# A change to a kernel

A Trainium2 kernel in raw Bass. Each change is traced through the code before it is run; then its result is given, and at the end why.

## The inputs

From the reference program:

~~~python
D_MODEL = 1024
BATCH = 1
SEQ = 256
DEPTH = 2
CONV_WIDTH = D_MODEL
CONV_K = 3
POOL_WIDTH = D_MODEL
POOL_GROUPS = 4
POOL_WINDOWS = (2, 4, 8, 16)
N_HEADS = 16
N_KV_HEADS = 4
HEAD_DIM = D_MODEL // N_HEADS
WINDOW = 128
BLOCK = 128
N_BUCKETS = 32
MAX_DISTANCE = 128
N_BRANCHES = 3
D_FF = -(-8 * D_MODEL // (3 * 256)) * 256
EPS = 1e-6
NEG_INF = -1e30
Q_WIDTH = N_HEADS * HEAD_DIM
KV_WIDTH = N_KV_HEADS * HEAD_DIM
IN_SIZES = (CONV_WIDTH, CONV_WIDTH, CONV_WIDTH, POOL_WIDTH, Q_WIDTH, KV_WIDTH, KV_WIDTH,
            D_MODEL, D_MODEL, D_MODEL)
IN_TOTAL = sum(IN_SIZES)
DEPTH_2 = 1
HG_HEADS = 4
HG_HD = 128
HG_WIDTH = HG_HEADS * HG_HD
HG_CHUNK = 64
NSA_HEADS = 8
NSA_KV_HEADS = 2
NSA_HD = 64
NSA_GROUP = NSA_HEADS // NSA_KV_HEADS
NSA_WIDTH = NSA_HEADS * NSA_HD
NSA_KV_WIDTH = NSA_KV_HEADS * NSA_HD
N_BRANCH = 3
CMP_BLOCK = 32
CMP_STRIDE = 16
CMP_HIDDEN = 256
SLC_BLOCK = 64
SLC_TOPK = 16
SLC_Q_CHUNK = 64
WIN = 512
WIN_Q_BLOCK = 128
ROPE_DIM = NSA_HD // 4
def setup_inputs(seed=0):
    out = dict(first_inputs(seed))
    for name, value in second_inputs(seed + 1).items():
        if name != "x":
            out[name + "_2"] = value
    return out
def setup_inputs(seed=0):
    import zlib
    import numpy as np
    out = dict(_drawn_inputs(seed))
    spreads = {}
    factors = {'pool_scale': 4.122,
     'attn_sink': 27.697,
     'g_ffn': 2.9,
     'g_final': 2.683,
     'norm1_g_2': 6.708,
     'hg_norm_g_2': 21.408,
     'q_norm_g_2': 91.269,
     'k_norm_g_2': 29.9,
     'pe_cmp_2': 200.0,
     'norm2_g_2': 19.899,
     'conv_b_2': 20.029}
    for name, (base, spread) in spreads.items():
        noise = np.random.default_rng([zlib.crc32(name.encode()), seed]).standard_normal(out[name].shape)
        drawn = base * np.exp(spread * noise) if base else spread * noise
        out[name] = __import__('jax').numpy.asarray(drawn.astype(out[name].dtype))
    for name, factor in factors.items():
        out[name] = (out[name] * factor).astype(out[name].dtype)
    return out
~~~

## The kernel

This version passes the check below. Parts that the changes do not touch are left out, as marked.

~~~python
from contextlib import ExitStack
import math
import numpy as np
import concourse.bass as bass
from concourse import mybir
F32 = mybir.dt.float32
F32R = mybir.dt.float32r
I32 = mybir.dt.int32
ALU = mybir.AluOpType
ACT = mybir.ActivationFunctionType
AX = mybir.AxisListType
P = 128
T = 256
NT = T // P
D = 1024
KT = D // P
L = 2
H1, KV1, HD = 16, 4, 64
PAIRS1 = H1 // 2
# ... lines 20 to 25 left out
FJ = FF // T
HELD = 2
EPS = 1e-6
# ... lines 29 to 35 stand in the diff
PI_LOW = 3.1415925
HG = 4
H2 = 8
NCMP = (T - 32) // 16 + 1
# ... lines 40 to 42 left out
PW = T + 2 * PADW
# ... lines 44 to 61 left out
assert all(len(steps) == ATT_STEPS for steps in ATT_LAYER)
# ... lines 63 to 65 left out
assert len(ADA_AT) == ADA_L
# ... lines 67 to 119 left out
    at, out = 0, {}
# ... lines 121 to 124 left out
PARAMS, NPARAM = columns(
    [("layer", L * 48), ("b_ada", 48), ("norm1", 8), ("norm2", 8),
     ("lb", 2 * HG), ("g_cols", 4), ("pe", 32), ("w_cmp2k", 256), ("w_cmp2v", 128),
     ("conv_w2", 132), ("conv_b2", 44), ("w_ng", KT * 24)])
# ... lines 129 to 132 left out
def kernel_body(nc, x_in, stream, ada, params, consts, masks, positions, rel_bias,
                      onehot, inv_count, sink, bias_rows, rows_in, c_in, norm_rows, out):
    with ExitStack() as ctx:
        def sb(name, shape, dt=F32):
            return ctx.enter_context(nc.sbuf_tensor(name, shape, dt))
        def sem(name):
            return ctx.enter_context(nc.semaphore(name))
# ... lines 140 to 154 left out
        prm = sb("prm", [P, NPARAM])
# ... lines 156 to 162 left out
        rel_bias_sb = sb("rel_bias_sb", [33, H1])
# ... lines 164 to 199 left out
        S1 = one(2, 2, T)
# ... lines 201 to 203 left out
        pads = one(3, 2 * PW)
# ... lines 205 to 215 left out
        def q_heads(j, odd):
            a = 4 * j % (H1 // 2) + odd
            return (q_first if j < 2 else q_last), slice(HD * odd, HD * (odd + 1)), \
                slice(HD * (1 - odd), HD * (2 - odd)), slice(a, a + 3, 2)
        onehot_sb = ao_first.rearrange("p a b -> p (a b)")[0:33, 0:512]
# ... lines 221 to 263 left out
        ang, turns, sinT, cosT = (two(NT, 8) for _ in range(4))
        q_ss, q_std, q_rec = (two(NT, NQ) for _ in range(3))
        k_ss, k_std, k_rec = (two(NT, NK) for _ in range(3))
        ho_ss, ho_dev, ho_rec = (two(NT, HG) for _ in range(3))
# ... lines 268 to 272 left out
        junk = arena[:, 0:KT * T].rearrange("p (a t) -> p a t", a=4)
        gate_sum, up_sum = S1[:, 1], stage
        conv_sum = arena[:, 8 * HG * T + 6 * T:8 * HG * T + 10 * T].rearrange("p (a b c) -> p a b c", a=2, b=2)
        moved = arena[:, D:D + 2 * T].rearrange("p (a t) -> p a t", a=2)
        junk2 = arena[:, 6 * KT * T:7 * KT * T].rearrange("p (a t) -> p a t", a=4)
        moved_tile = arena[:, 6144:6144 + NT * D].rearrange("p (n k t) -> p n k t", n=NT, k=KT)
# ... lines 279 to 288 left out
        bank = [psum[:, i, :] for i in range(8)]
        mod_dram = nc.dram_tensor("mod_rows", (2, D), F32, kind="Internal").ap()
        bias_dram = nc.dram_tensor("bias_by_distance", (H1 * SHIFTS * (SKEW + 1),), F32, kind="Internal").ap()
# ... lines 292 to 305 left out
        def prmc(name, a=0, n=None):
            at, w = PARAMS[name]
            return prm[:, at + a:at + (w if n is None else a + n)]
        def cc(name, a=0, n=None):
            at, w = CONSTS[name]
            return cst[:, at + a:at + (w if n is None else a + n)]
# ... lines 312 to 320 stand in the diff
                prmc("layer", 48 * l + 24, 24)
        w_loaded = [sem(f"w_loaded{i}") for i in range(RING)]
        small_loaded = sem("small_loaded")
        tables_in = sem("tables_in")
        bias_loaded = sem("bias_loaded")
        x_loaded = [sem("x_loaded0"), sem("x_loaded1")]
        block2_loaded = sem("block2_loaded")
        first_loaded = sem("first_loaded")
        first_tables = sem("first_tables")
        ada_loaded = [sem("ada_loaded0"), sem("ada_loaded1")]
        bias_psum = sem("bias_psum")
        bias_sb = sem("bias_sb")
        bias_out = sem("bias_out")
        bias_in = [sem(f"bias_in{g}") for g in range(H1 // BIAS_HEADS)]
# ... lines 335 to 339 left out
        x_ready = sem("x_ready")
# ... lines 341 to 345 left out
        h_ready = sem("h_ready")
# ... lines 347 to 497 left out
        def _(sp):
            w_, n_ = first_widths()
            sp.dma_start(x[:, 0, :], x_in[0:P, :]).then_inc(x_loaded[0], 16)
            sp.dma_start(ring[:, 0, 0:CHUNK // 2], stream[0][:, 0:CHUNK // 2]).then_inc(first_loaded, 16)
            sp.dma_start(x[:, 1, :], x_in[P:T, :]).then_inc(x_loaded[1], 16)
# ... lines 503 to 510 stand in the diff
            for dst, src in ((sinks[:, :], sink.partition_broadcast(P)),
                             (invc[:, :], inv_count.partition_broadcast(P))):
                sp.dma_start(dst, src).then_inc(small_loaded, 16)
            looped = AT[L, "c1v", 1] // RING * RING
            with sp.Fori(1, looped // RING) as it:
                for s in range(RING):
                    src = stream[it * RING + s]
                    sp.wait_ge(wl_ready, it * (2 * RING) + 2 * (s + 1 - RING))
                    sp.dma_start(ring[:, s, :], src).then_inc(w_loaded[s], 16)
            for g in range(looped, NCHUNKS):
                sp.wait_ge(wl_ready, 2 * (g - RING + 1))
                if STREAM[g - RING] in UNSPLIT:
                    sp.wait_ge(cmp_used, UNSPLIT.index(STREAM[g - RING]) // 2 + 1)
                sp.dma_start(ring[:, g % RING, :], stream[g]).then_inc(w_loaded[g % RING], 16)
            for i, q in enumerate(QUARTERS["rows"]):
                sp.wait_ge(out_ready, i + 1)
                sp.dma_start(out[q[0] * P:(q[0] + 1) * P, q[1] * 2 * T:(q[1] + 1) * 2 * T], x_quarter(q)) \
                    .then_inc(out_done, 16)
# ... lines 529 to 534 stand in the diff
                           by_distance.unsqueeze(1).broadcast_to([H1, SHIFTS, SKEW])).then_inc(bias_out, 16)
            pool.wait_ge(bias_out, 16)
            def bias_group(g):
# ... lines 538 to 553 left out
            for dst, src in ((rows_sb[:, :], rows_in.partition_broadcast(P)), (pair_mask[:, :], masks)):
                pool.dma_start(dst, src).then_inc(block2_loaded, 16)
# ... lines 556 to 568 left out
            pool.wait_ge(x_ready, 8 * L + 4)
# ... lines 570 to 580 left out
            for i in range(2):
                pool.wait_ge(*((x_scaled, NT) if i == 0 else (x_ready, 24)))
                pool.dma_start(gain[:, :], mod_dram[i].partition_broadcast(P)).then_inc(row_loaded, 16)
        @block.tensor
        def _(pe):
            def chunk(x, w, part):
                return split_of(x)[:, part, :].rearrange("p (k n) -> p k n", n=w)
# ... lines 588 to 591 left out
            def turn_tile(n, i, banks):
                for kt in range(KT):
                    if kt % 4 == 0:
                        pe.wait_ge(xs_ready, 4 * n + 2 * i + kt // 4 + 1)
                    mm = pe.transpose(bank[banks[kt // 4]][:, kt % 4 * P:(kt % 4 + 1) * P], xs[:, i, kt * P:(kt + 1) * P], ident)
                    if kt % 4 == 3:
                        mm.then_inc(tile_turned, 1)
# ... lines 599 to 606 stand in the diff
                    mm.then_inc(x_turned, 1)
            def product(out_, a, b, first, last):
                pe.matmul(out_, a[0], b[0], start=first, stop=False)
                pe.matmul(out_, a[0], b[1], start=False, stop=False)
                return pe.matmul(out_, a[1], b[0], start=False, stop=last)
            def project(b, c, rhs, ready={}, at=0, kts=KT, parts=(0, 1)):
                w = [chunk(c, T, part) for part in range(2)]
                to, cols = ([a(m) for m in range(2)] for a in (lambda m: bank[b][:, m * T:(m + 1) * T],
                                                               lambda m: slice(m * P, (m + 1) * P)))
                for m in parts:
                    for k in range(kts):
                        if m == parts[0] and k % 4 == 0:
                            high_wait(c, 1 if kts < KT else k // 4)
                        if m == parts[0] and k in ready:
                            pe.wait_ge(*ready[k])
                        for part in range(2):
                            pe.matmul(to[m], w[0][:, at + k, cols[m]], rhs[:, part, at + k, :],
                                      start=m == parts[0] and k + part == 0, stop=False)
                for m in parts:
                    for k in range(kts):
                        if m == parts[0] and k % 4 == 0:
                            split_wait(c, 1 if kts < KT else k // 4)
                        mm = pe.matmul(to[m], w[1][:, at + k, cols[m]], rhs[:, 0, at + k, :],
                                       start=False, stop=m == parts[-1] and k == kts - 1)
                return mm
            def project_both(b, c, parts=(0, 1), ready={}):
                w = [chunk(c, T, part) for part in range(2)]
                for m in parts:
                    for k in range(KT):
                        if m == 0 and k % 4 == 0:
                            high_wait(c, k // 4)
                        if m == 0 and k in ready:
                            pe.wait_ge(*ready[k])
                        pe.matmul(bank[b + m].rearrange("p (a t) -> p a t", a=2), w[0][:, k, m * P:(m + 1) * P], h[:, :, k, :],
                                  start=k == 0, stop=False)
                for m in parts:
                    for k in range(KT):
                        if m == 0 and k % 4 == 0:
                            split_wait(c, k // 4)
                        mm = pe.matmul(bank[b + m][:, T:2 * T], w[1][:, k, m * P:(m + 1) * P], h[:, 0, k, :],
                                       start=False, stop=k == KT - 1)
                return mm
            def tile_highs(b, c, i, half):
# ... lines 650 to 652 left out
                for m in range(2):
                    to = bank[b + m].rearrange("p (a t) -> p a t", a=2)[:, :, i * P:(i + 1) * P]
                    for k in range(4 * half, 4 * half + 4):
                        pe.matmul(to, w[:, k, m * P:(m + 1) * P], h[:, :, k, i * P:(i + 1) * P],
                                  start=i + k == 0, stop=False)
            def tile_lows(b, c, at, last):
                w = chunk(c, T, 1)
                for m in range(2):
                    for k in range(KT):
                        if m == 0 and k % 4 == 0:
                            split_wait(c, k // 4)
                        mm = pe.matmul(bank[b + m][:, T + at.start:T + at.stop], w[:, k, m * P:(m + 1) * P], h[:, 0, k, at],
                                       start=False, stop=last and k == KT - 1)
                return mm
            def project_rows(c, lhs, half, banks, ready={}, parts=(0, 1), ks=range(4)):
                k0 = 4 * half
                w = [chunk(c, 2 * T, part) for part in range(2)]
                for i in parts:
                    at = slice(i * P, (i + 1) * P)
                    for k in ks:
                        if i == parts[0] and k % 2 == 0:
                            high_wait(c, k // 2)
                        if i == parts[0] and k0 + k in ready:
                            pe.wait_ge(*ready[k0 + k])
                        for part in range(2):
                            pe.matmul(bank[banks[i]], lhs[:, part, k0 + k, at], w[0][:, k, :],
                                      start=k0 + k + part == 0, stop=False)
                for i in parts:
                    at = slice(i * P, (i + 1) * P)
                    for k in ks:
                        if i == parts[0] and k % 2 == 0:
                            split_wait(c, k // 2)
                        mm = pe.matmul(bank[banks[i]], lhs[:, 0, k0 + k, at], w[1][:, k, :],
                                       start=False, stop=k0 + k == KT - 1)
                return mm
            def pairs_of(semaphore, base):
                return {2 * j: (semaphore, base + j + 1) for j in range(KT // 2)}
            def project_tokens(b, c, parts=(0, 1), kts=range(KT), ready={}, weights=(0, 1)):
                w = [chunk(c, T, part) for part in range(2)]
                for m in parts:
                    to, at = bank[b][:, m * T:(m + 1) * T], slice(m * P, (m + 1) * P)
                    for k in kts if 0 in weights else ():
                        if m == parts[0] and k % 4 == 0:
                            high_wait(c, k // 4)
                        if (m, k) in ready:
                            pe.wait_ge(*ready[m, k])
                        for part in range(2):
                            pe.matmul(to, h[:, part, k, at], w[0][:, k, :], start=k + part == 0, stop=False)
                    for k in kts if 1 in weights else ():
                        if m == parts[0] and k % 4 == 0:
                            split_wait(c, k // 4)
                        mm = pe.matmul(to, h[:, 0, k, at], w[1][:, k, :], start=False, stop=k == KT - 1)
                return mm if 1 in weights else None
            def tile_rows(t):
                return {(i, 4 * a): (tile_ready, 4 * t + 2 * i + a + 1) for i in range(NT) for a in range(2)}
            def down(c, j, parts=(0, 1), ks=range(2), halves_=range(2), weights=(0, 1)):
                w = [chunk(c, D, part) for part in range(2)]
                def each(which, last):
                    for i in parts:
                        at = slice(i * P, (i + 1) * P)
                        for k in ks:
# ... lines 714 to 716 left out
                            for n in halves_:
                                cols = slice(n * 2 * T, (n + 1) * 2 * T)
                                for part in range(1 if which else 2):
                                    mm = pe.matmul(bank[4 + 2 * i + n], feed[:, part, place, at], w[which][:, k, cols],
                                                   start=j + k + part + which == 0, stop=last and j == FJ - 1 and k == 1)
                    return mm
                for which in weights:
                    mm = each(which, which == 1)
                return mm
            def two_token_jobs(names, bs, t, turned):
                (l, first), (_, second) = names
                rows_in_ = tile_rows(t)
                project_tokens(bs[0], (l, *first), (0,), ready=rows_in_)
                project_tokens(bs[1], (l, *second), (0,), range(4))
                turn_tile(t + 1, 1, turned)
                project_tokens(bs[1], (l, *second), (0,), range(4, KT))
                project_tokens(bs[0], (l, *first), (1,), ready=rows_in_).then_inc(job_done, 1)
                project_tokens(bs[1], (l, *second), (1,)).then_inc(job_done, 1)
# ... lines 735 to 739 left out
            for l in range(L):
                def scores(i):
# ... lines 742 to 746 left out
                    for hh in range(2):
                        head = 2 * p + hh
                        q_ = (q_first if head < H1 // 2 else q_last)[:, head % (H1 // 2), n * P:(n + 1) * P]
                        for part in range(2):
                            mm = pe.matmul(bank[4 + hh][:, 0:T], q_, k_pair[:, part, p // 2, :],
                                           start=part == 0, stop=part == 1)
                    mm.then_inc(s_done, 1)
                def turn(i):
# ... lines 755 to 759 left out
                    for hh in range(2):
                        for s in range(2):
                            mm = pe.transpose(bank[6][:, (2 * hh + s) * P:(2 * hh + s + 1) * P],
                                              S1[:, i % 2, hh, s * P:(s + 1) * P], ident)
                    mm.then_inc(pt_done, 1)
                def values(p):
# ... lines 766 to 768 left out
                    for hh in range(2):
                        for s in range(2):
                            mm = pe.matmul(bank[7][hh * HD:(hh + 1) * HD, 0:T],
                                           v1[:, s, p // 2 * HD:(p // 2 + 1) * HD], PT[:, hh, s, :],
# ... lines 773 to 781 stand in the diff
                    if name == "wo" and j % 2 == 0:
                        pe.wait_ge(*release(("wt", j + 1), l))
                    elif name in ("gate", "up"):
# ... lines 785 to 789 left out
                    if name == "kd":
                        if j == 0:
                            pe.wait_ge(act_evac, l * len(ACT_JOBS) + act_count(("k", 0)))
# ... lines 793 to 803 stand in the diff
                        if j == 0:
                            pe.wait_ge(yin_ready, l * 4 + 4)
                        mm = project(b, c, feed)
                    elif name == "wp":
                        pe.wait_ge(pm_ready, l * 4 + j + 1)
                        mm = project(b, c, feed, at=2 * j, kts=2)
# ... lines 810 to 873 left out
            def level(i):
# ... lines 875 to 881 left out
                for hd in range(HG):
                    for m in range(1 if last else 2):
                        tile = slice(m * P, (m + 1) * P)
                        if i == 0:
                            to, k_, q_ = bank[6 + hd // 2][:, (hd % 2 * 2 + m) * P:(hd % 2 * 2 + m + 1) * P], hk, hq[:, hd, tile]
                        else:
                            late = slice(hd * P, (hd + 1) * P) if last else slice((2 * hd + m) * P // 2, (2 * hd + m + 1) * P // 2)
                            to, k_, q_ = bank[6 + i % 2][:, late], hkh, hq_late[:, i % 2, late]
                        mm = pe.matmul(to, k_[:, hd, tile], q_, start=True, stop=True)
                mm.then_inc(level_done, 1)
            def rows(name, j, lhs, half, banks, ready={}, parts=(0, 1), ks=range(4)):
# ... lines 893 to 984 left out
            def scores2(q):
# ... lines 986 to 989 left out
                n, _, ps = unit2(2 * q)
# ... lines 991 to 1010 left out
            def values2(q):
                n, _, ps = unit2(2 * q)
# ... lines 1013 to 1170 left out
            for a in range(2):
                down(last, FJ - 1, (0,), halves_=(a,), weights=(0,))
            for a in range(2):
                down(last, FJ - 1, (0,), halves_=(a,), weights=(1,)).then_inc(down_used, 1)
            for a in range(2):
                down(last, FJ - 1, (1,), halves_=(a,)).then_inc(down_used, 1)
        @block.scalar
        def _(act):
            w_, n_ = first_widths()
            act.dma_start(cst[:, 0:w_], consts[:, 0:w_]).then_inc(first_tables, 16)
            act.dma_start(prm[:, 0:n_], params[:, 0:n_]).then_inc(first_tables, 16)
            def split_high(x, halves_=(0, 1)):
                if 0 in halves_:
                    act.wait_ge(*loaded(x))
                    if x in BEFORE:
                        act.wait_ge(*chunk_read(BEFORE[x]))
                if x == (0, "v", 0):
# ... lines 1188 to 1194 left out
            def square(k, order, i):
                q = QUARTERS[order][i]
                act.wait_ge(x_ready, 4 * k + i + 1)
                act.activation(junk[:, i], x_quarter(q), ACT.Square, accum_out=sum_sq[:, q[0], q[1]:q[1] + 1]) \
                    .then_inc(sq_ready, 1)
            def deviation(k, i):
                act.wait_ge(var_ready, 2 * k + i + 1)
                act.activation(dev[:, i:i + 1], var[:, i:i + 1], ACT.Sqrt, bias=eps_col, scale=1.0 / D).then_inc(std_ready, 1)
            def load_sqrt():
                act.activation(warm[:, 0:1], eps_col, ACT.Sqrt)
# ... lines 1205 to 1213 stand in the diff
                                             ACT.Copy, scale=g[:, kt:kt + 1])
                    ins.then_inc(t_high, 1)
            def tile_high_(t, i, banks):
# ... lines 1217 to 1220 left out
            def tile_moved(t, i, a, banks, g, shift):
                act.wait_ge(tile_turned, 4 * t + 2 * i + a + 1)
                for kt in range(4 * a, 4 * a + 4):
                    ins = act.activation(moved_tile[:, i, kt, :], bank[banks[a]][:, kt % 4 * P:(kt % 4 + 1) * P], ACT.Identity,
                                         bias=shift[:, kt:kt + 1], scale=g[:, kt:kt + 1])
                ins.then_inc(kt_moved, 1)
            act.wait_ge(x_ready, 4)
            def halves(b):
                return bank[b].rearrange("p (a b) -> p a b", a=2)
            for l in range(L):
                g_mix, g_ffn, _, _ = layer_params(l)
                if l == 0:
                    load_sqrt()
                    first_square(0)
                    deviation(0, 0)
# ... lines 1236 to 1246 stand in the diff
                    for hh in range(2):
                        act.activation(S1[:, i % 2, hh, :], S1[:, i % 2, hh, :], ACT.Exp, scale=-1.0,
                                       bias=nm[:, i % 2, hh:hh + 1], accum_out=rs[:, i % 2, hh:hh + 1])
# ... lines 1250 to 1260 left out
                for k, (name, j) in enumerate(LAYER_JOBS):
                    if name == "gate" and 2 <= j <= FJ - HELD:
                        next_high((l, "down", j - 2))
                    src = halves(k % 4)
# ... lines 1265 to 1271 left out
                    elif name in ("gate", "up") and j >= 1:
# ... lines 1273 to 1275 left out
                        if name == "gate":
                            next_high((l, name, j))
                            act.wait_ge(*release((name, j), l))
                            src = gate_sum
                    if (name, j) in GATES:
# ... lines 1281 to 1283 left out
                        act.activation(sig[:, i % 4], src, ACT.Tanh, scale=0.5) \
                            .then_inc(sig_ready if name == "gate" else act_evac, 1)
                    elif name == "q":
                        for odd in range(2):
                            q_, own, _, heads = q_heads(j, odd)
                            e = act.copy(q_[own, heads, :], src[own])
                        e.then_inc(q_high, 1)
                    elif name == "k":
                        for i in range(NT):
                            e = act.copy(k_twice[:, i], src[:, i, :].rearrange("p (h d) -> p h d", h=KV1).unsqueeze(2)
                                         .broadcast_to([P, KV1, 2, HD]))
                        e.then_inc(act_evac, 1)
                    elif name == "kd":
                        act.copy(k_pair[:, 0, 2 * j:2 * j + 2, :], src).then_inc(kd_high, 1)
                    elif name == "v":
# ... lines 1299 to 1305 stand in the diff
                            act.wait_ge(dve_evac, l * len(DVE_JOBS) + dve_count(("x", j - 1)))
                        act.copy(stage, src).then_inc(act_evac, 1)
                    elif name == "u":
                        if j >= 1:
                            act.wait_ge(pm_ready, l * 4 + j)
                        act.copy(padded[:, :, PADW:PADW + T], src).then_inc(act_evac, 1)
# ... lines 1312 to 1316 left out
                    if name == "wo" and j == 2:
                        square(2 * l + 1, "columns", 2)
                        deviation(2 * l + 1, 0)
# ... lines 1320 to 1322 left out
                        deviation(2 * l + 1, 1)
# ... lines 1324 to 1347 left out
                if l + 1 < L:
                    square(2 * l + 2, "rows", 0)
                    square(2 * l + 2, "rows", 1)
                    deviation(2 * l + 2, 0)
# ... lines 1352 to 1355 left out
                    deviation(2 * l + 2, 1)
# ... lines 1357 to 1398 left out
            def forget(j, b):
                job_wait("hf", j)
                pairs = slice(2 * j, 2 * j + 2)
                act.activation(hsig[:, pairs, :], halves(b), ACT.Sigmoid)
                act.activation(hk[:, pairs, :], halves(b), ACT.Sigmoid, scale=-1.0).then_inc(act_evac, 1)
            def queries(j, b):
                job_wait("hq", j)
                pairs = slice(2 * j, 2 * j + 2)
# ... lines 1407 to 1414 left out
            def hidden_gate(kv):
# ... lines 1416 to 1418 left out
                act.activation(hidg[:, kv], hidg[:, kv], ACT.Copy, scale=0.5, bias=0.5).then_inc(hid_sig, 1)
# ... lines 1420 to 1464 left out
            def keys_out():
                act.wait_ge(qk_turned, 2)
                for i in range(NT):
                    src, at = bank[2 + i].rearrange("p (a t) -> p a t", a=4), slice(i * P, (i + 1) * P)
# ... lines 1469 to 1622 left out
            deviation(5, 0)
# ... lines 1624 to 1627 left out
            deviation(5, 1)
# ... lines 1629 to 1657 left out
        def _(dve):
# ... lines 1659 to 1677 left out
            def split_value(dst, at, value):
                link(dve.tensor_copy(dst[:, 0, at], value))
                return low(dst[:, 1, at], value, dst[:, 0, at])
            dve.memset(eps_col, EPS).then_inc(x_ready, 1)
            dve.memset(padded, 0.0).then_inc(x_ready, 1)
            dve.memset(small[:, 57:58], 0.0).then_inc(x_ready, 1)
            dve.memset(small[:, 58:59], 0.0).then_inc(x_ready, 1)
            dve.wait_ge(x_ready, 4)
# ... lines 1686 to 1691 left out
            def first_square(i):
                dve.wait_ge(x_loaded[i], 16)
                link(dve.scalar_tensor_tensor(junk[:, 2 * i + 1], x[:, i, 2 * T:D], 1.0, x[:, i, 2 * T:D], ALU.mult, ALU.mult,
                                              accum_out=sum_sq[:, i, 1:2]))
            def first_variance(i):
                dve.wait_ge(sq_ready, 2 * i + 2)
# ... lines 1698 to 1708 stand in the diff
                        h[:, 0, kt, at].bitcast(F32), op1=ALU.subtract).then_inc(h_ready, 1)
            def scaled_tile(k, i):
                inverse(k, i)
                dve.wait_ge(gain_in, 16 * k)
                for a in range(2):
                    part = slice(a * 2 * T, (a + 1) * 2 * T)
                    stt(xs[:, i, part], x[:, i, part], inv_dev[:, i:i + 1], gain[:, part], op1=ALU.mult).then_inc(xs_ready, 1)
# ... lines 1716 to 1722 left out
            def add_quarter(q, b, scale=1.0):
                stt(x_quarter(q), bank[b], scale, x_quarter(q)).then_inc(x_ready, 1)
            for l in range(L):
                g_mix, g_ffn, p_scale, conv_w = layer_params(l)
                sink_sb = sinks[:, l * H1:(l + 1) * H1]
                if l == 0:
# ... lines 1729 to 1741 stand in the diff
                    u = i % 2
                    dve.wait_ge(s_done, l * UNITS1 + i + 1)
                    if i >= 2:
# ... lines 1745 to 1752 left out
                    for hh in range(2):
                        ins = dve.tensor_tensor_reduce(
                            S1[:, u, hh, :], bank[4 + hh][:, 0:T], bias_t[:, 2 * p + hh, k0:k0 + T], -HD ** -0.5,
                            minus_sinks[:, l * H1 + 2 * p + hh:l * H1 + 2 * p + hh + 1], ALU.add, ALU.min, nm[:, u, hh:hh + 1])
# ... lines 1757 to 1759 left out
                def softmax_out(i):
# ... lines 1761 to 1764 left out
                    for hh in range(2):
                        ins = dve.tensor_scalar(S1[:, u, hh, :], S1[:, u, hh, :], rd[:, u, hh:hh + 1], None, ALU.mult)
                    ins.then_inc(p_ready, 1)
                for k, (name, j) in enumerate(LAYER_JOBS):
# ... lines 1769 to 1772 left out
                    src = halves(k % 4)
# ... lines 1774 to 1782 left out
                    if name == "q":
                        dve.wait_ge(q_high, l * 4 + j + 1)
                        for odd in range(2):
                            q_, own, other, heads = q_heads(j, odd)
                            ins = low(q_[other, heads, :], src[own], q_[own, heads, :])
                        ins.then_inc(dve_evac, 1)
                    elif name == "kd":
                        dve.wait_ge(kd_high, l * 2 + j + 1)
                        low(k_pair[:, 1, pair, :], src, k_pair[:, 0, pair, :]).then_inc(dve_evac, 1)
                    if (name, j) == ("x", 0):
                        link(dve.memset(upad, 0.0))
                    if name == "x":
                        dve.wait_ge(act_evac, l * len(ACT_JOBS) + act_count(("c", j)))
                        dve.tensor_tensor(upad[:, :, 1:1 + T], src, stage, ALU.mult).then_inc(dve_evac, 1)
# ... lines 1797 to 1807 left out
                    elif name == "b":
                        if j >= 1:
                            dve.wait_ge(yin_ready, l * 4 + j)
                        dve.tensor_tensor(tmp, src, y1, ALU.mult).then_inc(dve_evac, 1)
# ... lines 1812 to 1835 left out
                    elif name == "wa":
                        i = GATES.index(("ga", j))
                        dve.wait_ge(act_evac, l * len(ACT_JOBS) + act_count(("ga", j)))
                        gated(merged[:, pair, :], sig[:, i % 4], src).then_inc(dve_evac, 1)
                    elif name == "wp":
                        i = GATES.index(("gp", j))
                        dve.wait_ge(act_evac, l * len(ACT_JOBS) + act_count(("gp", j)))
                        gated(tmp, sig[:, i % 4], src).then_inc(dve_evac, 1)
# ... lines 1844 to 1853 left out
                    elif name == "wt":
                        i = GATES.index(("gt", j))
                        dve.wait_ge(act_evac, l * len(ACT_JOBS) + act_count(("gt", j)))
                        gated(tmp, sig[:, i % 4], src).then_inc(dve_evac, 1)
# ... lines 1858 to 1881 left out
                    elif (name, j) == ("gate", 0):
                        dve.wait_ge(sig_ready, l * FJ + j + 1)
                        i = GATES.index((name, j))
                        gated(tmp, sig[:, i % 4], src).then_inc(dve_evac, 1)
# ... lines 1886 to 1889 left out
                    elif name == "up":
                        dve.wait_ge(dve_evac, l * len(DVE_JOBS) + dve_count(("gate", j)))
                        if j == 0:
                            stt(tmp, tmp, 0.5, src, op1=ALU.mult).then_inc(tok_ready, 1)
                            dve.wait_ge(tok_turned, l + 1)
                            split_value(feed, slice(0, 2), src).then_inc(act_ready, 1)
# ... lines 1896 to 1960 left out
            def final_in(i, a):
# ... lines 1962 to 1964 left out
                dve.wait_ge(x_ready, 16 + 2 * i + a + 1)
                dve.tensor_tensor(xs[:, i, a * 2 * T:(a + 1) * 2 * T], x_quarter(q), gain[:, a * 2 * T:(a + 1) * 2 * T],
                                  ALU.mult).then_inc(xg_ready, 1)
            def final_out(i):
# ... lines 1969 to 1982 left out
                for a in range(2):
                    part = slice(a * 2 * T, (a + 1) * 2 * T)
                    dve.tensor_scalar(xs[:, i, part], xs[:, i, part], inv2[:, one_], None, ALU.mult).then_inc(xs_ready, 1)
            def final_x(i):
                for a in range(2):
                    part = slice(a * 2 * T, (a + 1) * 2 * T)
                    ins = stt(x[:, i, part], x[:, i, part], inv_dev[:, i:i + 1], gain[:, part], op1=ALU.mult)
                ins.then_inc(x_scaled, 1)
            def final_moved(i, a):
                dve.wait_ge(tile_turned, 4 * (2 * L - 1) + 2 * i + a + 1)
                for k in range(4):
                    kt = 4 * a + k
# ... lines 1995 to 1997 left out
            def tile_split(n, i, a):
                if n == 1 or i == a:
                    dve.wait_ge(kt_moved, 2 * n + (i if n == 0 else 2 * i + a) + 1)
                kts, at = slice(4 * a, 4 * a + 4), slice(i * P, (i + 1) * P)
                value = moved_tile[:, i, kts, :]
                link(dve.tensor_copy(h[:, 0, kts, at], value))
                low(h[:, 1, kts, at], value, h[:, 0, kts, at]).then_inc(kt_ready, 1)
# ... lines 2005 to 2072 left out
            def level_blocks(i):
                pairs = blocks_of(hcum, i)
                return pairs, pairs[:, :, 0, 2 ** (i - 1) - 1:2 ** (i - 1)].broadcast_to([P, HG * T // 2 ** i, 2 ** (i - 1)])
            def key_exponent(i):
                pairs, block_end = level_blocks(i)
# ... lines 2078 to 2081 left out
                dve.tensor_tensor(blocks_of(hF, i)[:, :, 0, :], block_end, pairs[:, :, 0, :], ALU.subtract).then_inc(hdiff, 1)
# ... lines 2083 to 2089 left out
            def running_sum(i):
                pairs, block_end = level_blocks(i)
                dve.wait_ge(hexp_q, i)
                dve.wait_ge(hdiff, i)
                dve.tensor_tensor(pairs[:, :, 1, :], pairs[:, :, 1, :], block_end, ALU.add).then_inc(hcum_ready, 1)
# ... lines 2095 to 2119 left out
            def rope(at, count):
# ... lines 2121 to 2127 left out
                for b, op in ((0, ALU.subtract), (1, ALU.add)):
                    part = y[:, :, heads, 8 * b:8 * b + 8]
# ... lines 2130 to 2144 left out
            def hidden_value(kv):
# ... lines 2146 to 2150 left out
                for m in range(2):
                    src, gate = (a[:, m, :].rearrange("p (g n) -> p g n", g=2).unsqueeze(2).broadcast_to([P, 2, 4, NCMP])
# ... lines 2153 to 2155 left out
            def compressed_in():
                dve.wait_ge(cmp_scored, 1)
                src = bank[3][:, 0:NT * 8 * NCMP].rearrange("p (n j g c) -> p n g j c", n=NT, j=4, g=2)
# ... lines 2159 to 2372 left out
            def out_in(i, a, ready):
                dve.wait_ge(*ready)
                q, b = (i, a), 4 + 2 * a + i
                link(dve.tensor_tensor(bank[b], bank[b], gain[:, a * 2 * T:(a + 1) * 2 * T], ALU.mult))
                dve.tensor_tensor(x_quarter(q), x_quarter(q), bank[b], ALU.add).then_inc(x_ready, 1)
            def out_scaled(i):
                inverse(5, i)
                for a in range(2):
                    part = slice(a * 2 * T, (a + 1) * 2 * T)
                    dve.tensor_scalar(xs[:, i, part], x[:, i, part], inv_dev[:, i:i + 1], None, ALU.mult).then_inc(xs_ready, 1)
# ... lines 2383 to 2450 left out
def shape_constants():
    c = np.zeros((P, NCONST), np.float32)
    def put(name, a):
        at, w = CONSTS[name]
# ... lines 2455 to 2473 left out
    onehot = np.zeros((33, 512), np.float32)
    onehot[t5_bucket(rel), np.arange(512)] = 1.0
    onehot[32] = np.abs(rel) > WINDOW
# ... lines 2477 to 2482 left out
    return dict(consts=c, masks=masks, onehot=onehot, inv_count=(np.float32(1.0) / ends).reshape(-1),
                bias_rows=np.full((1, H1), NEG, np.float32))
# ... lines 2485 to 2494 left out
        parts = {"b": by_columns(w, 0, D), "c": by_columns(w, D, D), "x": by_columns(w, 2 * D, D),
                 "u": by_columns(w, 3 * D, D), "q": by_columns(w, 4 * D, D), "k": by_columns(w, 5 * D, T),
                 "v": by_columns(w, 5 * D + T, T), "ga": by_columns(w, 5 * D + 2 * T, D),
                 "gp": by_columns(w, 6 * D + 2 * T, D), "gt": by_columns(w, 7 * D + 2 * T, D),
                 "wa": by_columns(a["w_a_out"][l], 0, D), "wt": by_columns(a["w_attn_out"][l], 0, D),
                 "wo": by_quarters(a["w_o"][l]),
# ... lines 2501 to 2515 left out
    parts = {"hq": by_columns(w, 0, 512), "hf": by_columns(w, 512, 512), "hi": by_halves((1024, 512)),
             "hg": by_halves((1536, 512)), "nq": by_halves(*[(2048 + (h // 2 + h % 2 * 4) * HD, HD) for h in range(H2)]),
             "kk": by_halves((2560, P), (2816, P), (3072, P), (2688, P)),
             "vv": side((2944, P), (3200, P)),
             "c1k": by_rows_cmp(a["w_cmp1_2"][0, 0]), "c1v": by_rows_cmp(a["w_cmp1_2"][0, 1]),
             "out": [quarters[i] for i in (0, 2, 1, 3)], "fa": by_columns(a["w_up_2"][0], 0, FF),
# ... lines 2522 to 2528 left out
def lay_out_params(a):
    out = np.empty((P, NPARAM), np.float32)
    def put(name, v, at=0):
        c, _ = PARAMS[name]
# ... lines 2533 to 2577 left out
~~~

## The check

Each version is built for the chip and then run in the instruction-level simulator with its race detector on. The run must end, and the outputs must be finite and agree with the reference within bounds. A version can fail by a data race, a semaphore race, a deadlock, NaN or inf, wrong values, a read of memory that it has not written, or a refusal by the build. The simulator fills memory that was never written with NaN and refuses most reads of bytes that still belong to an earlier tile.

## Change 1, to the kernel above

~~~diff
--- before.py
+++ after.py
@@ -29,7 +29,7 @@
 NEG = -1e30
 CHUNK = 2048
 RING = 4
-FIRST_BANK = ((2, 3, 4, 5), (6, 7, 2, 3))
+FIRST_BANK = ((2, 3, 4, 5), (6, 2, 3, 4))
 F_MIN = 2.0 ** -63
 ROUND = 1.5 * 2.0 ** 23
 TWO_PI = (6.28125, float(np.float32(1.934051513671875e-3)), 2 * math.pi - 6.28125 - 1.934051513671875e-3)
@@ -312,9 +312,8 @@
         ident = cc("ident")
         def first_widths():
             at_, w_ = CONSTS["ident"]
-            n_ = L * 48
-            assert PARAMS["layer"] == (0, n_) and at_ == 0
-            return w_, n_
+            assert PARAMS["layer"] == (0, L * 48) and at_ == 0
+            return w_, P
         inv_diag = xs[:, :, 0:P]
         def layer_params(l):
             return prmc("layer", 48 * l, 8), prmc("layer", 48 * l + 8, 8), prmc("layer", 48 * l + 16, 8), \
@@ -503,8 +502,6 @@
             sp.dma_start(ring[:, 0, CHUNK // 2:CHUNK], stream[0][:, CHUNK // 2:CHUNK]).then_inc(w_loaded[0], 16)
             for s in (1, 2):
                 sp.dma_start(ring[:, s, :], stream[s]).then_inc(w_loaded[s], 16)
-            for dst, src in ((rel_bias_sb[0:32, :], rel_bias), (rel_bias_sb[32:33, :], bias_rows), (onehot_sb, onehot)):
-                sp.dma_start(dst, src).then_inc(bias_loaded, 16)
             sp.dma_start(ring[:, 3, :], stream[3]).then_inc(w_loaded[3], 16)
             sp.dma_start(cst[:, w_:NCONST], consts[:, w_:NCONST]).then_inc(tables_in, 16)
             sp.dma_start(prm[:, n_:NPARAM], params[:, n_:NPARAM]).then_inc(tables_in, 16)
@@ -529,6 +526,9 @@
             sp.wait_ge(out_done, 64)
         @block.gpsimd
         def _(pool):
+            pool.wait_ge(x_loaded[0], 16)
+            for dst, src in ((rel_bias_sb[0:32, :], rel_bias), (rel_bias_sb[32:33, :], bias_rows), (onehot_sb, onehot)):
+                pool.dma_start(dst, src).then_inc(bias_loaded, 16)
             pool.wait_ge(bias_sb, 1)
             by_distance = S1.rearrange("p u h s -> p (u h s)")[0:H1, 0:SKEW]
             pool.dma_start(bias_dram.rearrange("(h q n) -> h q n", h=H1, q=SHIFTS)[:, :, 0:SKEW],
@@ -599,8 +599,8 @@
             def turn_first(i, pairs):
                 for c in pairs:
                     pe.wait_ge(xs_ready, 2 * i + 2)
-                    if i == 1 and c >= 2:
-                        pe.wait_ge(h_ready, 2 * c - 2)
+                    if i == 1 and c >= 1:
+                        pe.wait_ge(h_ready, 2 * c)
                     for kt in (2 * c, 2 * c + 1):
                         mm = pe.matmul(bank[FIRST_BANK[i][c]][:, kt % 2 * P:(kt % 2 + 1) * P], x[:, i, kt * P:(kt + 1) * P],
                                        inv_diag[:, i, :], start=True, stop=True)
@@ -773,9 +773,6 @@
                                            start=(s == 0), stop=(s == 1))
                     mm.then_inc(pv_done, 1)
                 for k, (name, j) in enumerate(LAYER_JOBS):
-                    if k == 2 and l == 0:
-                        pe.wait_ge(bias_loaded, 48)
-                        pe.matmul(bank[4][0:H1, :], rel_bias_sb[:, :], onehot_sb, start=True, stop=True).then_inc(bias_psum, 1)
                     if k < 2 and l > 0:
                         continue
                     c = (l, name, 0 if name == "wp" else j)
@@ -793,11 +790,18 @@
                         mm = turn_pairs(b, lambda m, i: k_twice[:, i, 2 * j + m].rearrange("p a d -> p (a d)"))
                     elif name == "v":
                         pairs_in = {(i, 2 * c_): (h_ready, KT * i + 2 * c_ + 2) for i in range(NT) for c_ in range(4)}
+                        pe.wait_ge(x_ready, 2)
+                        for _ in range(3):
+                            pe.matmul(bank[0], pads[:, 0, 0:P], pads[:, 0, 0:2 * T], start=True, stop=True)
                         turn_first(0, range(4))
-                        project_tokens(b, c, (0,), ready=pairs_in, weights=(0,))
-                        turn_first(1, range(4))
-                        project_tokens(b, c, (0,), weights=(1,))
-                        mm = project_tokens(b, c, (1,), ready=pairs_in)
+                        project_tokens(b, c, (0,), range(4), ready=pairs_in, weights=(0,))
+                        pe.wait_ge(bias_loaded, 48)
+                        pe.matmul(bank[7][0:H1, :], rel_bias_sb[:, :], onehot_sb, start=True, stop=True).then_inc(bias_psum, 1)
+                        turn_first(1, range(2))
+                        project_tokens(b, c, (0,), range(4, KT), ready=pairs_in, weights=(0,))
+                        turn_first(1, range(2, 4))
+                        project_tokens(b, c, (1,), ready=pairs_in, weights=(0,))
+                        mm = project_tokens(b, c, weights=(1,))
                     elif name == "k":
                         mm = project_tokens(b, c)
                     elif name == "wa":
@@ -1205,9 +1209,9 @@
             def first_square(i):
                 act.wait_ge(x_loaded[i], 16)
                 act.activation(junk[:, 2 * i], x[:, i, 0:2 * T], ACT.Square, accum_out=sum_sq[:, i, 0:1]).then_inc(sq_ready, 2)
-            def first_high(i, g):
+            def first_high(i, g, pairs):
                 at = slice(i * P, (i + 1) * P)
-                for c in range(4):
+                for c in pairs:
                     act.wait_ge(x_turned, 4 * i + c + 1)
                     for kt in (2 * c, 2 * c + 1):
                         ins = act.activation(h[:, 0, kt, at], bank[FIRST_BANK[i][c]][:, kt % 2 * P:(kt % 2 + 1) * P],
@@ -1236,11 +1240,12 @@
                     act.wait_ge(first_loaded, 16)
                     act.copy(split_of((0, "v", 0))[:, 0, 0:CHUNK // 2], ring[:, 0, 0:CHUNK // 2]).then_inc(wh_ready, 1)
                     act.wait_ge(first_tables, 32)
-                    first_high(0, g_mix)
+                    first_high(0, g_mix, (0, 1))
+                    first_square(1)
+                    first_high(0, g_mix, (2, 3))
+                    deviation(0, 1)
                     split_high((0, "v", 0), (1,))
-                    first_square(1)
-                    deviation(0, 1)
-                    first_high(1, g_mix)
+                    first_high(1, g_mix, range(4))
                     split_high((0, "k", 0))
                 def exps(i):
                     act.wait_ge(negmax, l * UNITS1 + i + 1)
@@ -1299,7 +1304,7 @@
                         act.copy(v1, src).then_inc(act_evac, 1)
                     if (l, name, j) == (0, "k", 0):
                         act.wait_ge(bias_psum, 1)
-                        act.activation(S1.rearrange("p u h s -> p (u h s)")[0:H1, 0:512], bank[4][0:H1, :], ACT.Copy,
+                        act.activation(S1.rearrange("p u h s -> p (u h s)")[0:H1, 0:512], bank[7][0:H1, :], ACT.Copy,
                                        scale=HD ** 0.5).then_inc(bias_sb, 1)
                     if name == "c":
                         if j >= 1:
@@ -1698,11 +1703,11 @@
                 dve.tensor_tensor(var[:, i:i + 1], sum_sq[:, i, 0:1], sum_sq[:, i, 1:2], ALU.add).then_inc(var_ready, 1)
             def first_inverse(i):
                 inverse(0, i)
-                dve.wait_ge(first_tables, 32)
+                dve.wait_ge(first_tables, 16 * (i + 1))
                 dve.tensor_scalar(inv_diag[:, i, :], ident, inv_dev[:, i:i + 1], None, ALU.mult).then_inc(xs_ready, 2)
-            def first_low(i, g):
+            def first_low(i, g, pairs):
                 at = slice(i * P, (i + 1) * P)
-                for kt in range(KT):
+                for kt in (2 * c + a for c in pairs for a in range(2)):
                     if kt % 2 == 0:
                         dve.wait_ge(t_high, 4 * i + kt // 2 + 1)
                     stt(h[:, 1, kt, at], bank[FIRST_BANK[i][kt // 2]][:, kt % 2 * P:(kt % 2 + 1) * P], g[:, kt:kt + 1],
@@ -1729,13 +1734,14 @@
                     first_square(0)
                     first_variance(0)
                     first_inverse(0)
-                    first_low(0, g_mix)
+                    first_low(0, g_mix, (0, 1))
                     first_square(1)
                     first_variance(1)
+                    first_low(0, g_mix, (2, 3))
+                    first_inverse(1)
+                    first_low(1, g_mix, range(4))
                     split_low((0, "v", 0), 0)
-                    first_inverse(1)
                     split_low((0, "v", 0), 1)
-                    first_low(1, g_mix)
                     split_low((0, "k", 0))
                 def softmax_in(i):
                     p, n = divmod(i, NT)
~~~

### Trace

**Step 1. The hunks in order.**
- `FIRST_BANK[1]` goes from (6,7,2,3) to (6,2,3,4).
- `first_widths` returns n_ = 128 instead of 96, which moves the split of the `prm` load.
- The three bias DMAs (`rel_bias_sb`, `onehot_sb`, `bias_loaded`) move from the sync queue to gpsimd, behind `x_loaded[0]`.
- `turn_first` for i=1 waits on `h_ready` ≥ 2c for c ≥ 1.
- The bias matmul leaves job k==2 and bank 4. It is now inside job "v" on bank 7.
- Job "v" gains three matmuls of `pads` into bank 0, a wait on `x_ready` 2, and a new order of projections.
- `first_high` and `first_low` take `pairs`. ScalarE and VectorE interleave the two tiles differently.
- The ScalarE bias copy reads bank 7.
- `first_inverse(i)` waits on `first_tables` 16·(i+1) instead of 32.
- `split_low` of "v" runs after `first_low(1)`.

**Step 2. Bank reuse in `turn_first`.** Tile 0 uses banks 2,3,4,5. Tile 1 uses 6 with no wait, then 2 at `h_ready` ≥ 2, 3 at ≥ 4 and 4 at ≥ 6. `first_low` adds one per kt, after waiting on `t_high`. So `h_ready` = 2 means both engines have read bank 2, 4 covers bank 3, and 6 covers bank 4. Bank 5 is not reused here. All three waits match their readers.

**Step 3. Does the new order deadlock?**
- ScalarE: high(0; pairs 0,1), square(1), high(0; 2,3), deviation(0,1), v high half 1, high(1), k.
- VectorE: low(0; 0,1) up to `h_ready` 4, square and variance 1 (`sq_ready` 4 = 2+2), low(0; 2,3) up to 8, inverse(1), low(1) up to 16, then the v lows.
- TensorE: turn tile 0, project k 0..3 (`h_ready` 2 and 4), bias, turn tile 1 pairs 0,1 (`xs_ready` 4), project k 4..7, turn pairs 2,3, then project part 1 up to `h_ready` 16.

ScalarE's deviation(0,1) needs variance(1), which needs `t_high` 2 and square(1); both come earlier on ScalarE. TensorE's k=4 `high_wait` needs v half 1, which comes before high(1). ScalarE's high(1; pair 2) needs `x_turned` 7. That needs `h_ready` 8 for the projection, reached by low(0). No cycle appears.

**Step 4. Bias loads on gpsimd.** The destinations are unchanged. TensorE waits for 48, the full total of three DMAs, so no partial count is used. The gpsimd wait on `x_loaded[0]` 16 is that semaphore's single printed increment. Bank 7 is absent from the new `FIRST_BANK`. ScalarE reads it after `bias_psum` 1, before the attention `values` jobs use bank 7; the waits of those jobs are left out.

**Step 5. The added matmuls.** `x_ready` 2 follows the memsets of `eps_col` and `padded`, both on VectorE. The operands are `pads[:, 0, 0:128]` and `[0:512]`, within 2·PW ≥ 512. The line that defines `padded` as a view of `pads` is left out, so its cover of these bytes is not shown. Their output in bank 0 is dropped by the next start if b is 0.

**Step 6. `first_tables`.** ScalarE issues
`act.dma_start(cst[:, 0:w_], ...).then_inc(first_tables, 16)` and
`act.dma_start(prm[:, 0:n_], ...).then_inc(first_tables, 16)`
back to back, with no wait between. Before, every printed wait on it was 32, the full total. Now `first_inverse(0)` waits for 16 and reads `ident`, which is `cst`. Can 16 be reached without `cst` having landed? Both DMAs have 128 partitions of 512 bytes, so each spreads over 16 engines that finish independently. The count can be 16 from the `prm` DMA's completions, or 9 from one and 7 from the other.

The Trainium skill's page "DMA: Bandwidth & Descriptors" says that completion is not FIFO per issuing engine. It also says that with two DMAs in flight on one semaphore a wait for the first's share can pass before its data landed. Same queue therefore does not close it. Does an earlier VectorE wait order `cst`? The path before is `x_loaded[0]`, `sq_ready` and the deviation through `std_ready`. ScalarE's own table wait comes only before `first_high`, after deviation(0,0), so none of these waits for the tables in the printed lines. The wait at 16 can be met by different increments, and the `ident` read is then unordered with its load. The passing code has separate semaphores for `x_loaded0`/`x_loaded1` and for `first_loaded` against `w_loaded[0]`, which are just such partial uses.

**Step 7. The split of `prm`.** n_ = 128 covers 0:128 and the second load covers 128:NPARAM, so nothing is doubled. Readers of columns 96..127 were served by `tables_in` and are now served by `first_tables`, which ScalarE waits for at 32 early. VectorE reaches `first_inverse(1)` at 32.

**Step 8. Accumulation in job "v".** `project_tokens` puts m=0 in columns 0:256 and m=1 in 256:512 of one bank, with `start=k + part == 0` for each m. Before, m=0 finished highs and lows before m=1 started. Now the order is m=0 highs, m=1 highs, then `project_tokens(b, c, weights=(1,))` for both. Does the start of m=1 hurt m=0? The Trainium skill's page "PSUM — Partial Sum Buffer" says `first_mm` clears the written bits of the whole 2 KiB bank over the quadrants written. After m=1's start, the bits of columns 0:256 are clear. The low matmul for m=0, k=0 has `start=False`, so it overwrites the high sums, and k=1..7 add to that. On the chip, `v` for tokens 0..127 in layer 0 would keep only the product with the low weight part: finite and far too small. `project` avoids this with `start=m == parts[0] and ...`; `project_tokens` does not.

**Step 9. Weighing.** There are two faults. The count of 16 on `first_tables` is met at the very start, in VectorE's first use of the tables, and is a property of the program on every schedule: the two increments are unordered and the wait takes either. The lost high sums are equally certain. With the race detector on, the semaphore should be reported first. If the detector took DMAs of one queue as ordered, the run would still fail, by the fault of step 8 instead. The forecast is a semaphore race.

Verdict before the run: it fails with a semaphore race (chance of passing: 3 in 100).

### Result

The version failed with a semaphore race.

~~~text
SemaphoreRace: DVE (I-12458) waits for semaphore $111 first_tables >= 16, which can be met by Activation (I-10471) (incremented it to 16) and also by Activation (I-10472) (incremented it to 32): on hardware the wait may pass after either.
~~~

## Trying a fix

Step 6 names the race: DVE's wait for `first_tables` >= 16 (I-12458) can be met by either Activation DMA, I-10471 or I-10472. Only 32 proves `cst` landed. Step 8's loss is mended too: tile 1's start must not clear tile 0's unfinished high sums.

~~~diff
--- before.py
+++ after.py
@@ -698,9 +698,11 @@
                             pe.wait_ge(*ready[m, k])
                         for part in range(2):
-                            pe.matmul(to, h[:, part, k, at], w[0][:, k, :], start=k + part == 0, stop=False)
+                            pe.matmul(to, h[:, part, k, at], w[0][:, k, :],
+                                      start=k + part == 0 and (m == 0 or 1 in weights), stop=False)
                     for k in kts if 1 in weights else ():
                         if m == parts[0] and k % 4 == 0:
                             split_wait(c, k // 4)
-                        mm = pe.matmul(to, h[:, 0, k, at], w[1][:, k, :], start=False, stop=k == KT - 1)
+                        mm = pe.matmul(to, h[:, 0, k, at], w[1][:, k, :], start=False,
+                                       stop=k == KT - 1 and (0 in weights or m == parts[-1]))
                 return mm if 1 in weights else None
             def tile_rows(t):
@@ -1704,5 +1706,5 @@
             def first_inverse(i):
                 inverse(0, i)
-                dve.wait_ge(first_tables, 16 * (i + 1))
+                dve.wait_ge(first_tables, 32)
                 dve.tensor_scalar(inv_diag[:, i, :], ident, inv_dev[:, i:i + 1], None, ALU.mult).then_inc(xs_ready, 2)
             def first_low(i, g, pairs):
~~~

Waiting for 32 needs both DMAs, and nothing that fills them waits on VectorE. In job "v" the first start clears the whole bank, so tile 1's highs overwrite cleared columns and both tiles' lows add, as in `project`. Calls with both weights keep their flags. The remaining risks are left-out calls with split weights, the unprinted view `padded` that must cover the bytes of `pads`, and left-out waits around bank 7. Chance of passing: 82 in 100.

The patched version passed the check.

The run confirms that the three changed statements, in two hunks, together pass; it was not run on a chip. The wait of 32 cures the race but over-orders: VectorE's first read of `ident` needs only `cst`, and now waits for `prm` too, so that overlap, a part of the change, is given up. A semaphore for the `prm` load alone would keep it. No run tested the `start` and `stop` edits alone, and their effect on left-out calls that split the weights cannot be read from the printed lines.

## Why change 1 failed

The rule is in the message: the wait may pass after either increment. The Trainium skill's page on DMA adds that completion is not FIFO per issuing engine, so one queue does not help. Before the change the wait for 32, the full total, protected the read of `ident`. A chip could be harmed too: `inv_diag` could be built from a partly loaded identity (not run).

The trace in hindsight. Step 6 decided it, and it holds. The result settles the doubt in step 9: for this wait the detector does not take the increments of these two DMAs of one queue as ordered.

No run showed the fault of step 8, since the race was reported first. The patched version mends it together with the race, so it stays an argument from the code and the rule of the written bits. The patched version passes with the `pads` matmuls and the use of bank 7 in place, the points that steps 5 and 4 left open on omitted lines; the check found no fault there.

To carry over. When a change lowers a wait on a semaphore that several DMAs in flight increment, check that each increment the new count leaves out is ordered after the wait, or after the increments that the wait counts. Two DMAs in flight together give neither order, even on one issuing queue, so there a wait for one of them alone needs its own semaphore; a wait for the full total, as in the patched version, proves both.
